# A change to a kernel

A Trainium2 kernel in Tile. Each change is traced through the code before it is run; then its result is given, and at the end why.

## The inputs

From the reference program:

~~~python
D_MODEL = 1024
BATCH = 1
SEQ = 512
DEPTH = 2
DEC_BATCH = 8
DEC_SEQ = 1
PAST_LEN = 1024
PAGE_SIZE = 128
N_A = DEPTH // 2
N_B = DEPTH - N_A
MEM_TOKENS = 256
MEM_HEADS = 4
MEM_W = D_MODEL // 4
MEM_HD = MEM_W // MEM_HEADS
MIX_MAIN = D_MODEL - MEM_W
RET_HEADS = 6
RET_HD = MIX_MAIN // RET_HEADS
RET_CHUNK = 128
SWA_HEADS = 12
SWA_KV_HEADS = 4
SWA_HD = MIX_MAIN // SWA_HEADS
WINDOW = 128
D_FF = 4 * D_MODEL
EPS = 1e-6
kernel_name = 'yoco_retention_swa_sink_memory_decoder'
F32 = jnp.float32
_drawn_inputs = setup_inputs
def setup_inputs(seed: int = 0) -> dict:
    key = jax.random.key(seed)
    ks = jax.random.split(key, 24)
    nrm = lambda k, shape, s: s * jax.random.normal(k, shape, jnp.float32)
    gain = lambda k, shape: 1.0 + 0.02 * jax.random.normal(k, shape, jnp.float32)
    return {
        'x_prompt': nrm(ks[0], (BATCH, SEQ, D_MODEL), 1.0),
        'x_sample': nrm(ks[1], (DEC_BATCH, DEC_SEQ, D_MODEL), 1.0),
        'cache_mem_k': nrm(ks[2], (DEPTH, DEC_BATCH, MEM_TOKENS, MEM_HEADS, MEM_HD), 1.0),
        'cache_mem_v': nrm(ks[3], (DEPTH, DEC_BATCH, MEM_TOKENS, MEM_HEADS, MEM_HD), 1.0),
        'state_ret': nrm(ks[4], (N_A, DEC_BATCH, RET_HEADS, RET_HD, RET_HD), 0.3),
        'cache_swa_k': nrm(ks[5], (DEC_BATCH, WINDOW, SWA_KV_HEADS, SWA_HD), 1.0),
        'cache_swa_v': nrm(ks[6], (DEC_BATCH, WINDOW, SWA_KV_HEADS, SWA_HD), 1.0),
        'mem_prompt': nrm(ks[7], (BATCH, MEM_TOKENS, D_MODEL), 1.0),
        'norm_mix': gain(ks[8], (DEPTH, D_MODEL)),
        'w_in_a': nrm(ks[9], (N_A, D_MODEL, 4 * MIX_MAIN + MEM_W), D_MODEL ** -0.5),
        'w_out_a': nrm(ks[10], (N_A, MIX_MAIN + MEM_W, D_MODEL), (MIX_MAIN + MEM_W) ** -0.5),
        'w_in_b': nrm(ks[11], (N_B, D_MODEL, MIX_MAIN + MEM_W), D_MODEL ** -0.5),
        'w_out_b': nrm(ks[12], (N_B, MIX_MAIN + MEM_W, D_MODEL), (MIX_MAIN + MEM_W) ** -0.5),
        'attn_sinks': nrm(ks[13], (N_B, SWA_HEADS), 1.0),
        'norm_mem': gain(ks[14], (DEPTH, D_MODEL)),
        'w_mem_kv': nrm(ks[15], (DEPTH, D_MODEL, 2 * MEM_W), D_MODEL ** -0.5),
        'norm_kv': gain(ks[16], (D_MODEL,)),
        'w_kv': nrm(ks[17], (D_MODEL, 2 * SWA_KV_HEADS * SWA_HD), D_MODEL ** -0.5),
        'norm_mlp': gain(ks[18], (DEPTH, D_MODEL)),
        'w_up': nrm(ks[19], (DEPTH, D_MODEL, D_FF), D_MODEL ** -0.5),
        'w_down': nrm(ks[20], (DEPTH, D_FF, D_MODEL), D_FF ** -0.5),
        'norm_final': gain(ks[21], (D_MODEL,)),
    }
def setup_inputs(seed=0):
    import zlib
    import numpy as np
    out = dict(_drawn_inputs(seed))
    spreads = {}
    factors = {'attn_sinks': 2.854, 'norm_mem': 2.773, 'norm_kv': 7.772, 'norm_final': 7.513}
    for name, (base, spread) in spreads.items():
        noise = np.random.default_rng([zlib.crc32(name.encode()), seed]).standard_normal(out[name].shape)
        drawn = base * np.exp(spread * noise) if base else spread * noise
        out[name] = jnp.asarray(drawn.astype(out[name].dtype))
    for name, factor in factors.items():
        out[name] = (out[name] * factor).astype(out[name].dtype)
    return out
~~~

## The kernel

This version passes the check below. Parts that the changes do not touch are left out, as marked.

~~~python
import math
from contextlib import ExitStack, contextmanager
import numpy as np
import concourse.bacc as bacc
import concourse.bass as bass
import concourse.tile as tile
from concourse import mybir
from concourse.bass_utils import run_bass_kernel_spmd
F32 = mybir.dt.float32
F32R = mybir.dt.float32r
I32 = mybir.dt.int32
AF = mybir.ActivationFunctionType
ALU = mybir.AluOpType
AX = mybir.AxisListType
P = 128
D = 1024
KT = D // P
T = 512
NB = 8
TT = T + NB
HALF = TT // 2
MEM = 256
RH = 6
NCH = T // P
SH = 12
FFG = 8
FK = 4
EPS = 1e-6
NEG = -1e30
DK = P ** -0.5
SCALE = 64 ** -0.5
RS = -8192.0
def alibi_slopes(n):
    def pow2(m):
        start = 2.0 ** (-8.0 / m)
        return [start ** (i + 1) for i in range(m)]
    if math.log2(n).is_integer():
        s = pow2(n)
    else:
        c = 2 ** int(math.floor(math.log2(n)))
        s = pow2(c) + pow2(2 * c)[0::2][: n - c]
    return np.asarray(s, np.float32)
SLOPES = alibi_slopes(SH)
LOG_G = np.log1p(-(2.0 ** (-5.0 - np.arange(RH)))).astype(np.float32)
G1 = [float(x) for x in np.exp(LOG_G)]
GC = [float(x) for x in np.exp(np.float32(P) * LOG_G)]
def head_of(blk, half):
    return 6 * (blk // 3) + 3 * half + blk % 3
GAINS = ("mix0", "mix1", "mem0", "mem1", "kv", "mlp0", "mlp1", "final")
def constants():
    idx = np.arange(P, dtype=np.float32)
    diff = idx[None, :] - idx[:, None]
    dec = np.where(diff >= 0, np.exp(np.maximum(diff, 0)[None] * LOG_G[:, None, None]), 0.0)
    wq = np.exp((idx + 1.0)[None, :] * LOG_G[:, None])
    dist = idx[:, None] + P - np.arange(2 * P, dtype=np.float32)[None, :]
    sb = np.zeros((P, P + 1), np.float32)
    msk = np.zeros((P, 2, P), np.float32)
    for j in range(4):
        for h in range(SH):
            sb[32 * j + h] = -SLOPES[h] * (P - np.arange(P + 1, dtype=np.float32))
    for b in range(NB):
        msk[b, b // 4, 32 * (b % 4):32 * (b % 4) + 32] = 1.0
    groups = {
        "c": {"ident": np.eye(P), "ones": np.ones((P, 1))},
        "ca": {"decay": (dec * DK).transpose(1, 0, 2), "wq": np.broadcast_to(wq[None], (P, RH, P)),
               "wk": np.exp((P - 1.0 - idx)[:, None] * LOG_G[None, :]) * DK},
        "cb": {"nd": np.where((dist >= 0) & (dist <= P), -dist, NEG), "sbias": sb, "msk": msk},
    }
    return {g: {n: np.ascontiguousarray(a, np.float32).reshape(P, -1) for n, a in c.items()} for g, c in groups.items()}
CONSTS = constants()
def build(tc, d, o):
    nc = tc.nc
    with ExitStack() as ctx:
        pool = lambda name, bufs, **kw: ctx.enter_context(tc.tile_pool(name=name, bufs=bufs, **kw))
# ... lines 75 to 78 left out
        sp = pool("sp", 2)
        banks = dict(mm=3, ws=2, wt=2, ot=1)
        pp = pool("pp", 1, space=bass.MemoryType.PSUM)
        now = {}
        @contextmanager
        def phase(name, **tags):
            with tc.tile_pool(name=name, bufs=1) as w:
                now["w"], now["tags"] = w, tags
                yield
        def ps(name, role):
            return pp.tile([P, 512], F32, name=name, tag=role, bufs=banks[role])
        def half(name, dt=F32, shape=None):
            return hp.tile(shape or [P, 4, TT], dt, name=name, tag="half")
        def blk(name, shape=None, tag="blk"):
            return now["w"].tile(shape or [P, TT], F32, name=name, tag=tag, bufs=now["tags"][tag])
        def ld(name, shape):
            return blk(name, shape, "ld")
        def small(name, shape, tag=None):
            return sp.tile(shape, F32, name=name, tag=tag or name)
        f = lambda ap: ap.bitcast(F32)
        v2 = lambda ap: ap.rearrange("p (a b) -> p a b", a=2)
        class Pair:
            def __init__(self, name):
                self.name, self.t = name, {}
            def _at(self, part, kt):
                k = part, kt // 4
                if k not in self.t:
                    self.t[k] = half(f"{self.name}{part}{kt // 4}", F32R)
                return self.t[k][:, kt % 4, :]
            def hi(self, kt, sl=slice(0, TT), rows=slice(0, P)):
                return self._at("h", kt)[rows, sl]
            def lo(self, kt, sl=slice(0, TT), rows=slice(0, P)):
                return self._at("l", kt)[rows, sl]
            def put(self, kt, src, sl=slice(0, TT), rows=slice(0, P)):
                nc.scalar.copy(out=self.hi(kt, sl, rows), in_=src)
                nc.vector.tensor_sub(out=self.lo(kt, sl, rows), in0=src, in1=f(self.hi(kt, sl, rows)))
        gains = cp.tile([P, len(GAINS), KT], F32, name="gains")
        sinks = cp.tile([P, SH + 1], F32, name="sinks")
        qdm = cp.tile([P, 2, NB, 32], F32, name="qdm")
        x = [cp.tile([P, TT], F32, name=f"x{i}") for i in range(KT)]
        nc.sync.dma_start(out=gains, in_=d["gains"])
        idle = cp.tile([P, 512], mybir.dt.bfloat16, name="idle")
        nc.vector.memset(idle, 0.0)
        t = ps("idle", "ot")
        for _ in range(10):
# ... lines 124 to 127 left out
        def const(group, get):
            n = sum(a.shape[1] for a in CONSTS[group].values())
            t = get([P, n], F32, name=group)
            nc.sync.dma_start(out=t, in_=d[group])
            out, i = [], 0
            for a in CONSTS[group].values():
                out.append(t[:, i:i + a.shape[1]])
                i += a.shape[1]
            return out
        ident, ones = const("c", cp.tile)
        def gain(name, kt):
            return gains[:, GAINS.index(name), kt:kt + 1]
        def chunk(src, n, name, get=wp.tile):
            raw = wp.tile([P, n], F32, name=f"{name}r", tag="wr")
            wh = get([P, n], F32R, name=f"{name}h", tag="wh")
            wl = get([P, n], F32R, name=f"{name}l", tag="wl")
            def fill(s=slice(0, n)):
                nc.sync.dma_start(out=raw[:, s], in_=src[:, s])
                nc.scalar.copy(out=wh[:, s], in_=raw[:, s])
                nc.vector.tensor_sub(out=wl[:, s], in0=raw[:, s], in1=f(wh[:, s]))
            return (wh, wl), fill
        def weights(*args, **kw):
            w, fill = chunk(*args, **kw)
            fill()
            return w
        halves = [slice(i * HALF, i * HALF + HALF) for i in range(2)]
        def product(t, w, act, b, s, order, nb, k):
            wh, wl = w
            for kt in order:
                ws = slice((kt * nb + b) * P, (kt * nb + b + 1) * P)
                for m, (w, a) in enumerate(((wh, act.hi), (wh, act.lo), (wl, act.hi))):
                    nc.tensor.matmul(t, w[:, ws], a(kt, halves[s]), start=kt == k[0] and m == 0, stop=kt == k[-1] and m == 2)
        def project(src, act, name, order=range(KT), nb=1):
            w = weights(src, len(order) * nb * P, name)
            for b in range(nb):
                for s, ts in enumerate(halves):
                    t = ps(f"{name}{b}{s}", "mm")[:, :HALF]
                    product(t, w, act, b, s, order, nb, order)
                    yield b, ts, t
        def split(a, kt, g):
            nc.scalar.mul(out=a.hi(kt), in_=x[kt], mul=gain(g, kt))
            nc.vector.scalar_tensor_tensor(
                out=a.lo(kt), in0=x[kt], scalar=gain(g, kt), in1=f(a.hi(kt)), op0=ALU.mult, op1=ALU.subtract)
        def split_gain(name, g):
            a = Pair(name)
            for kt in range(KT):
                split(a, kt, g)
            return a
        def rsqrt(out, v):
            n = list(v.shape)
            j, u, t = (small(f"rq{i}", n) for i in "jut")
            nc.vector.tensor_scalar(out=j.bitcast(I32), in0=v.bitcast(I32), scalar1=1, scalar2=None,
                                    op0=ALU.arith_shift_right)
            nc.vector.tensor_scalar(out=u.bitcast(I32), in0=j.bitcast(I32), scalar1=-1.0, scalar2=float(0x5F3759DF),
                                    op0=ALU.mult, op1=ALU.add)
            c = 1.0
            for i in range(3):
# ... lines 185 to 190 left out
        class Rms:
            def __init__(self, n, cw, name, tag):
                self.n, self.cw, self.name, self.tag = n, cw, name, tag
                self.acc = blk(f"{name}acc", [P, n], tag)
            def add(self, kt, src, eng=None):
                sq = self.acc if kt == 0 else blk(f"{self.name}sq{kt}", [P, self.n], self.tag)
                nc.scalar.square(out=sq, in_=src)
                if kt:
                    (eng or (nc.vector if kt == KT - 1 else nc.gpsimd)).tensor_add(out=self.acc, in0=self.acc, in1=sq)
            def finish(self):
                n, cw, name = self.n, self.cw, self.name
                nch = n // cw
                t = ps(f"{name}ms", "ot")
                for i in range(nch):
                    nc.tensor.matmul(t[:cw, i:i + 1], self.acc[:, i * cw:i * cw + cw], ones[:, 0:1], start=True, stop=True)
                v, y = small(f"rv{nch}", [cw, nch]), small(f"ry{nch}", [cw, nch])
                nc.vector.tensor_scalar(out=v, in0=t[:cw, 0:nch], scalar1=1.0 / D, scalar2=EPS, op0=ALU.mult, op1=ALU.add)
                rsqrt(y, v)
                r = rp.tile([P, n], F32, name=f"{name}r", tag="rms")
                per = 512 // cw
                for i in range(0, nch, per):
                    k = min(per, nch - i)
                    t = ps(f"{name}mt{i}", "wt")
                    for m in range(k):
                        nc.tensor.transpose(t[:, m * cw:m * cw + cw], y[:, i + m:i + m + 1].to_broadcast([cw, P]),
                                            ident[:cw, :cw])
                    nc.scalar.copy(out=r[:, i * cw:(i + k) * cw], in_=t[:, :k * cw])
                return y, r
        def rms(name, tag="blk"):
            m = Rms(TT, TT // 5, name, tag)
            for kt in range(KT):
                m.add(kt, x[kt])
            return m
        def evac(out, ts, t, r, scale=1.0):
            nc.vector.scalar_tensor_tensor(out=out[:, ts], in0=t, scalar=scale / RS, in1=r[:, ts], op0=ALU.mult, op1=ALU.mult)
        def normed(m, jobs):
            r = m.finish()[1]
            for out, scale in jobs:
                nc.vector.scalar_tensor_tensor(out=out, in0=out, scalar=scale / RS, in1=r, op0=ALU.mult, op1=ALU.mult)
            return r
        def first(m, jobs):
            for src, act, name, out in jobs:
                for _, ts, t in project(src, act, name):
                    nc.scalar.copy(out=out[:, ts], in_=t)
            return normed(m, [(j[-1], 1.0) for j in jobs])
        def residual(mb, ts, t):
            nc.vector.tensor_add(out=x[mb][:, ts], in0=t, in1=x[mb][:, ts])
        memkv, memx, ca, cb = {}, {}, {}, {}
        def mem_load():
            t = half("memx", shape=[P, KT, MEM])
            nc.sync.dma_start(out=t, in_=d["memT"])
            memx["x"] = [t[:, kt, :] for kt in range(KT)]
        def mem_rms():
            m = Rms(MEM, P, "mem", "qkv")
            for kt in range(KT):
                m.add(kt, memx["x"][kt])
            rt, r = m.finish()
            memx["rt"] = cp.tile([P, 2], F32, name="mem_rt")
            memx["r"] = cp.tile([P, MEM], F32, name="mem_r")
            nc.vector.tensor_scalar(out=memx["rt"], in0=rt, scalar1=1.0 / RS, scalar2=None, op0=ALU.mult)
            nc.vector.tensor_scalar(out=memx["r"], in0=r, scalar1=1.0 / RS, scalar2=None, op0=ALU.mult)
        def mem_kv(l):
            mh = half(f"mh{l}", F32R, [P, KT, MEM])
            ml = half(f"ml{l}", F32R, [P, KT, MEM])
            for kt in range(KT):
                if kt == KT // 2:
                    yield
                g, m = gain(f"mem{l}", kt), memx["x"][kt]
                nc.scalar.mul(out=mh[:, kt, :], in_=m, mul=g)
                nc.vector.scalar_tensor_tensor(
                    out=ml[:, kt, :], in0=m, scalar=g, in1=f(mh[:, kt, :]), op0=ALU.mult, op1=ALU.subtract)
            kT = cp.tile([P, 2, MEM], F32, name=f"memk{l}")
            v = cp.tile([P, 2, MEM], F32, name=f"memv{l}")
            for mb in range(2):
                wh, wl = weights(d["w_mem_kv"][l, mb], KT * P, f"wmk{l}{mb}")
                t = ps(f"memk{l}{mb}", "mm")[:, :MEM]
                for kt in range(KT):
                    ws = slice(kt * P, kt * P + P)
                    for m, (w, a) in enumerate(((wh, mh), (wh, ml), (wl, mh))):
                        nc.tensor.matmul(t, w[:, ws], a[:, kt, :], start=kt == 0 and m == 0, stop=kt == KT - 1 and m == 2)
                nc.vector.tensor_mul(out=kT[:, mb, :], in0=t, in1=memx["r"])
                yield
            for i in range(2):
                wh, wl = weights(d["w_mem_kv"][l, 2 + i], KT * P, f"wmv{l}{i}")
                t = ps(f"memv{l}{i}", "mm")[:, :2 * P].rearrange("p (s e) -> p s e", s=2)
                for s in range(2):
                    ms = slice(s * P, s * P + P)
                    for kt in range(KT):
                        ws = slice(kt * P, kt * P + P)
                        for m, (a, w) in enumerate(((mh, wh), (ml, wh), (mh, wl))):
                            nc.tensor.matmul(t[:, s, :], a[:, kt, ms], w[:, ws],
                                             start=kt == 0 and m == 0, stop=kt == KT - 1 and m == 2)
                for s in range(2):
                    nc.scalar.mul(out=v[:, s, i * P:i * P + P], in_=t[:, s, :], mul=memx["rt"][:, s:s + 1])
                yield
            nc.gpsimd.dma_start(out=o["mem_k"][l], in_=kT)
            nc.gpsimd.dma_start(out=o["mem_v"][l], in_=v)
            memkv[l] = (kT, v)
        def mem_attention(l, qm, out):
            kT, v = memkv[l]
            for bl in range(2):
                for hh in range(2):
                    r = slice(64 * hh, 64 * hh + 64)
                    p = [blk(f"p{l}{bl}{hh}{qp}", [P, 2, MEM], "wp") for qp in range(2)]
                    for qp in range(2):
                        s = ps(f"ms{l}{bl}{hh}{qp}", "ws").rearrange("p (b m) -> p b m", b=2)
                        for b in range(2):
                            q0 = (2 * qp + b) * P
                            nc.tensor.matmul(s[:, b, :], qm[bl][r, q0:q0 + P], kT[r, bl, :], start=True, stop=True)
                        nm, sm, ri = (small(n, [P, 2]) for n in ("nm", "sm", "ri"))
                        nc.vector.tensor_reduce(out=nm, in_=s, axis=AX.X, op=ALU.max, negate=True)
                        for b in range(2):
                            nc.scalar.activation(out=p[qp][:, b, :], in_=s[:, b, :], func=AF.Exp,
                                                 bias=nm[:, b:b + 1], accum_out=sm[:, b:b + 1])
                        nc.vector.reciprocal(out=ri, in_=sm)
                        for b in range(2):
                            pb = p[qp][:, b, :]
                            nc.vector.tensor_scalar(out=pb, in0=pb, scalar1=ri[:, b:b + 1], scalar2=None, op0=ALU.mult)
                    pv = ps(f"mo{l}{bl}{hh}", "ot")
                    for mh in range(2):
                        t = ps(f"mt{l}{bl}{hh}{mh}", "wt")
                        for qb in range(NCH):
                            nc.tensor.transpose(t[:, qb * P:qb * P + P], p[qb // 2][:, qb % 2, mh * P:mh * P + P], ident)
                        pT = blk(f"mpT{l}{bl}{hh}{mh}", [P, T], "wpT")
                        (nc.scalar.copy if mh else nc.vector.tensor_copy)(out=pT, in_=t)
                        nc.tensor.matmul(pv[r, :], v[:, mh, (2 * bl + hh) * 64:(2 * bl + hh) * 64 + 64], pT,
                                         start=mh == 0, stop=mh == 1)
                    out.put(6 + bl, pv[r, :], slice(0, T), r)
                    yield
        def mem_sample(l, qm, out):
            for bl in range(2):
                for hh in range(2):
                    r = slice(64 * hh, 64 * hh + 64)
                    nc.vector.tensor_copy(out=qdm[r, bl, :, 2 * bl + hh], in_=qm[bl][r, T:TT])
            for g in range(2):
                s = ps(f"ss{l}{g}", "ws")[:, 0:MEM]
                for j in range(4):
                    kc = ld(f"kc{l}{g}{j}", [P, 2, MEM])
                    nc.sync.dma_start(out=kc, in_=d["mem_k"][l, :, 4 * g + j])
                    for bl in range(2):
                        nc.tensor.matmul(s[32 * j:32 * j + 32, :], qdm[:, bl, 4 * g + j, :], kc[:, bl, :],
                                         start=bl == 0, stop=bl == 1, tile_position=(0, 32 * j))
                p = blk(f"sp{l}{g}", [P, MEM], "wp")
                nm, sm, ri = (small(n, [P, 1]) for n in ("snm", "ssm", "sri"))
                nc.vector.tensor_reduce(out=nm, in_=s, axis=AX.X, op=ALU.max, negate=True)
                nc.scalar.activation(out=p, in_=s, func=AF.Exp, bias=nm, accum_out=sm)
                nc.vector.reciprocal(out=ri, in_=sm)
                nc.vector.tensor_scalar(out=p, in0=p, scalar1=ri, scalar2=None, op0=ALU.mult)
                t = ps(f"st{l}{g}", "wt")[:, 0:MEM]
                for mh in range(2):
                    nc.tensor.transpose(t[:, mh * P:mh * P + P], p[:, mh * P:mh * P + P], ident)
                pT = blk(f"spT{l}{g}", [P, 2, P], "wpT")
                nc.vector.tensor_copy(out=pT.rearrange("p a b -> p (a b)"), in_=t)
                ov = ps(f"sv{l}{g}", "ot")[:, 0:MEM]
                for j in range(4):
                    vc = ld(f"vc{l}{g}{j}", [P, 2, MEM])
                    nc.sync.dma_start(out=vc, in_=d["mem_v"][l, :, 4 * g + j])
                    for mh in range(2):
                        nc.tensor.matmul(ov[32 * j:32 * j + 32, :], pT[:, mh, 32 * j:32 * j + 32], vc[:, mh, :],
                                         start=mh == 0, stop=mh == 1, tile_position=(0, 32 * j))
                osb = blk(f"so{l}{g}", [P, MEM], "wp")
                nc.scalar.copy(out=osb, in_=ov)
                tv = ps(f"sx{l}{g}", "wt")[:, 0:MEM].rearrange("p (l j c) -> p l j c", l=2, j=4)
                for bl in range(2):
                    nc.tensor.transpose(tv[:, bl], osb[:, bl * P:bl * P + P], ident)
                res = small("mres", [P, 2, 4])
                for bl in range(2):
                    for hh in range(2):
                        r = slice(64 * hh, 64 * hh + 64)
                        nc.vector.tensor_copy(out=res[r, bl, :], in_=tv[r, bl, :, 2 * bl + hh])
                for bl in range(2):
                    out.put(6 + bl, res[:, bl, :], slice(T + 4 * g, T + 4 * g + 4))
                yield
        def retention(h, q, k, v, out):
# ... lines 365 to 367 left out
                t = ps(f"rt{h}{i}", "wt")
# ... lines 369 to 378 left out
            t = ps(f"rs{h}", "ws")
# ... lines 380 to 385 left out
            t = ps(f"rk{h}", "ws")
            for n in range(NCH):
                nc.tensor.matmul(t[:, n * P:n * P + P], ktok[:, n, :], vtok[:, n, :], start=True, stop=True)
            S = blk(f"S{h}", [P, NCH, P], "wpT")
# ... lines 390 to 398 left out
                t = ps(f"rb{h}{g}", "wt").rearrange("p (b e) -> p b e", e=P)
# ... lines 400 to 409 left out
            NG = NCH + 2
# ... lines 411 to 433 left out
            tx, ty = ps(f"rx{h}", "wt"), ps(f"ry{h}", "wt")
# ... lines 435 to 437 left out
            nc.vector.tensor_copy(out=out[:, T:TT].rearrange("p (g j) -> p g j", g=2),
                                  in_=ty[:, 0:2 * P].rearrange("p (g j c) -> p g j c", g=2, j=4)[:, :, :, 0])
        def win_pair(kb, q, kT, vt, out, role):
            for qb in range(NCH):
                qs = slice(qb * P, qb * P + P)
                k0 = 0 if qb else P
                nk = 2 * P - k0
                ks = slice((qb - 1) * P + k0, qb * P + P)
                ot = ps(f"wo{kb}{qb}", "ot")
                for hh in range(2):
                    r = slice(64 * hh, 64 * hh + 64)
                    g = 2 * kb + hh
                    s = [ps(f"ws{g}{qb}{i}", role if i else "ws").rearrange("p (b m) -> p b m", b=2) for i in range(2)]
                    sv = [s[i // 2][:, i % 2, k0:] for i in range(3)]
                    for i in range(3):
                        nc.tensor.matmul(sv[i], q[3 * kb + i][r, qs], kT[r, ks], start=True, stop=True)
                    p = blk(f"wp{g}{qb}", [P, 3, 2 * P], "wp")
                    pv = p[:, :, k0:]
                    hq = 6 * kb + 3 * hh
                    for i in range(3):
                        nc.vector.scalar_tensor_tensor(out=pv[:, i, :], in0=cb["nd"][:, k0:], scalar=float(SLOPES[hq + i]),
                                                       in1=sv[i], op0=ALU.mult, op1=ALU.add)
                    m, nm, sm, es = (small(f"w{i}", [P, 3]) for i in ("m", "nm", "sm", "es"))
                    sk = sinks[:, hq:hq + 3]
                    nc.vector.tensor_reduce(out=m, in_=pv, axis=AX.X, op=ALU.max)
                    nc.vector.tensor_max(out=m, in0=m, in1=sk)
                    nc.vector.tensor_scalar(out=nm, in0=m, scalar1=-1.0, scalar2=None, op0=ALU.mult)
                    nc.vector.tensor_sub(out=es, in0=sk, in1=m)
                    nc.scalar.activation(out=es, in_=es, func=AF.Exp)
                    for i in range(3):
                        nc.scalar.activation(out=pv[:, i, :], in_=pv[:, i, :], func=AF.Exp, bias=nm[:, i:i + 1],
                                             accum_out=sm[:, i:i + 1])
                    nc.vector.tensor_add(out=sm, in0=sm, in1=es)
                    nc.vector.reciprocal(out=sm, in_=sm)
                    for i in range(3):
                        nc.gpsimd.tensor_scalar(out=pv[:, i, :], in0=pv[:, i, :], scalar1=sm[:, i:i + 1], scalar2=None,
                                                op0=ALU.mult)
                    kbs = range(k0 // P, 2)
                    for kk in kbs:
                        t = ps(f"wt{g}{qb}{kk}", "wt")
                        for i in range(3):
                            nc.tensor.transpose(t[:, i * P:i * P + P], p[:, i, kk * P:kk * P + P], ident)
                        pT = blk(f"wpT{g}{qb}{kk}", [P, 3 * P], "wpT")
                        nc.scalar.copy(out=pT, in_=t[:, 0:3 * P])
                        nc.tensor.matmul(ot[r, 0:3 * P], vt[:, qb - 1 + kk, g * 64:g * 64 + 64],
                                         pT, start=kk == k0 // P, stop=kk == 1)
                for i in range(3):
                    out.put(3 * kb + i, ot[:, i * P:i * P + P], qs)
                yield
        def win_sample(q, kT, vs, out):
            for i in range(6):
                for hh in range(2):
# ... lines 490 to 497 left out
            for g in range(2):
                s = ps(f"wss{g}", "ws")[:, 0:P + 1]
# ... lines 500 to 522 left out
                t = ps(f"wst{g}", "wt")
# ... lines 524 to 539 left out
                osb = blk(f"wsosb{g}", [P, MEM], "wp")
                nc.scalar.copy(out=osb, in_=ov)
                tv = ps(f"wsx{g}", "wt")[:, 0:MEM].rearrange("p (l j c) -> p l j c", l=2, j=4)
                for kb in range(2):
                    nc.tensor.transpose(tv[:, kb], osb[:, kb * P:kb * P + P], ident)
                res = small("wres", [P, 6, 4])
                for i in range(6):
                    for hh in range(2):
                        r = slice(64 * hh, 64 * hh + 64)
                        nc.vector.tensor_copy(out=res[r, i, :], in_=tv[r, i // 3, :, head_of(i, hh)])
                for i in range(6):
                    out.put(i, res[:, i, :], slice(T + 4 * g, T + 4 * g + 4))
                yield
        def mlp(l, last):
            a = split_gain(f"f{l}", f"mlp{l}")
            m = rms(f"f{l}")
            r = {}
            side = iter(()) if last else mem_kv(1)
            def up(g):
                hid = Pair(f"hid{l}{g}")
                us = [blk(f"u{l}{g}{mb}s", tag="u") for mb in range(FK)]
                src = lambda mb: (d["w_up"][l, g * FK + mb], a, f"u{l}{g}{mb}")
                if not r:
                    r[0] = first(m, [(*src(mb), us[mb]) for mb in range(2)])
                for mb, u in enumerate(us):
                    if g or mb > 1:
                        for _, ts, t in project(*src(mb)):
                            evac(u, ts, t, r[0])
                    nc.vector.scalar_tensor_tensor(out=u, in0=u, scalar=0.0, in1=u, op0=ALU.max, op1=ALU.mult)
                    hid.put(mb, u)
                if g:
                    next(side, None)
                return hid
            def down(g, hid):
                for n in range(KT // 2):
                    for b, ts, t in project(d["w_down"][l, g, n], hid, f"d{l}{g}{n}", range(FK), 2):
                        residual(2 * n + b, ts, t)
            def down_last(g, hid):
                ws = [weights(d["w_down"][l, g, n], FK * 2 * P, f"d{l}{g}{n}", get=wp.tile if n < 3 else now["w"].tile)
                      for n in range(KT // 2)]
                norm = iter(())
                for s, ts in enumerate(halves):
                    m = Rms(HALF, HALF // 4, f"y{s}", f"y{s}")
                    for mb in range(KT):
                        t = ps(f"d{l}{g}{mb}{s}", "mm")[:, :HALF]
                        product(t, ws[mb // 2], hid, mb % 2, s, range(FK), 2, range(FK))
                        residual(mb, ts, t)
                        m.add(mb, x[mb][:, ts])
                        next(norm, None)
                    steps(norm, 99)
                    norm = final(m, s, ts)
                steps(norm, 99)
            prev = up(0)
            for g in range(1, FFG):
                cur = up(g)
                down(g - 1, prev)
                prev = cur
            (down_last if last else down)(FFG - 1, prev)
        def steps(work, n=1):
            for _ in range(n):
                next(work, None)
        def layer_a():
            orq = [half(f"orq{i}") for i in range(2)]
            oret = [orq[h // 4][:, h % 4, :] for h in range(RH)]
            qm = [orq[1][:, 2 + i, :] for i in range(2)]
            out = Pair("oa")
            def beside():
                yield from mem_kv(0)
                yield from mem_sample(0, qm, out)
                yield from mem_attention(0, qm, out)
            side = beside()
            a = Pair("a")
            nc.gpsimd.memset(qdm, 0.0)
            chunks = [chunk(d["w_in_a"][i], D, f"qm{i}") for i in range(2)]
            acc = {(i, s): ps(f"qm{i}{s}", "ws" if i and s else "mm")[:, :HALF] for i in range(2) for s in range(2)}
            for kt in range(KT):
                if kt % 2 == 0:
                    for _, fill in chunks:
                        fill(slice(kt * P, kt * P + 2 * P))
                nc.sync.dma_start(out=x[kt], in_=d["xT"][:, kt, :])
                split(a, kt, "mix0")
                for (i, s), t in acc.items():
                    product(t, chunks[i][0], a, 0, s, [kt], 1, range(KT))
            m = Rms(TT, TT // 5, "a", "qkv")
            for kt in range(KT):
                m.add(kt, x[kt], nc.vector)
            for (i, s), t in acc.items():
                nc.scalar.copy(out=qm[i][:, halves[s]], in_=t)
            r = normed(m, [(q, SCALE) for q in qm])
            decay, wq, ca["wk"] = const("ca", now["w"].tile)
            ca["decay"] = decay.rearrange("p (h q) -> p h q", h=RH)
            ca["wq"] = wq.rearrange("p (h q) -> p h q", h=RH)
            nc.sync.dma_start(out=sinks, in_=d["sinks"])
            for h in range(RH):
                qkv = [blk(f"{s}{h}", tag="qkv") for s in "qkv"]
                for i in range(3):
                    for _, ts, t in project(d["w_in_a"][2 + 3 * h + i], a, f"qkv{h}{i}"):
                        evac(qkv[i], ts, t, r)
                    if h:
                        steps(side)
                retention(h, *qkv, oret[h])
                if h == 0:
                    mem_load()
                    mem_rms()
            steps(side, 99)
            for h in range(RH):
                gt = blk(f"gt{h}")
                for _, ts, t in project(d["w_in_a"][20 + h], a, f"ga{h}"):
                    evac(gt, ts, t, r, 0.5)
                th = blk(f"th{h}")
                nc.scalar.activation(out=th, in_=gt, func=AF.Tanh)
                nc.vector.scalar_tensor_tensor(out=gt, in0=th, scalar=1.0, in1=gt, op0=ALU.add, op1=ALU.mult)
                nc.vector.tensor_mul(out=gt, in0=gt, in1=oret[h])
                out.put(h, gt)
            for mb in range(KT):
                for _, ts, t in project(d["w_out_a"][mb], out, f"oa{mb}", [6, 7, 0, 1, 2, 3, 4, 5]):
                    residual(mb, ts, t)
        def layer_b():
            kvx = split_gain("kv", "kv")
            b = split_gain("b", "mix1")
            m = rms("b", "wp")
            r = None
            sb = now["w"].tile
            cb["qdw"] = sb([P, 2, NB, 32], F32, name="qdw")
            nc.gpsimd.memset(cb["qdw"], 0.0)
            cb["nd"], cb["sbias"], msk = const("cb", sb)
            cb["msk"] = msk.rearrange("p (g q) -> p g q", g=2)
            qb_ = [half(f"qb{i}") for i in range(2)]
            q = [qb_[i // 4][:, i % 4, :] for i in range(8)]
            qm = q[6:8]
            kvb = half("kvb", shape=[P, 4 * TT])
            kT = [kvb[:, i * TT:(i + 1) * TT] for i in range(2)]
            vt = kvb[:, 2 * TT:2 * TT + NCH * MEM].rearrange("p (n e) -> p n e", n=NCH)
            vT = [blk(f"vT{i}") for i in range(2)]
            src = lambda i: (d["w_kv"][i], kvx, f"kv{i}")
            r = first(m, [(*src(i), kT[i]) for i in range(2)])
            for i in range(2):
                for _, ts, t in project(*src(2 + i)):
                    evac(vT[i], ts, t, r)
            nc.gpsimd.dma_start(out=o["swa_kp"], in_=kvb[:, 0:2 * TT].rearrange("p (i t) -> p i t", i=2)[:, :, T - P:T])
            for n in range(2):
                t = ps(f"vtokp{n}", "wt")
                for m in range(2):
                    for i in range(2):
                        nc.tensor.transpose(t[:, m * MEM + i * P:m * MEM + i * P + P],
                                            vT[i][:, (2 * n + m) * P:(2 * n + m + 1) * P], ident)
                nc.scalar.copy(out=vt[:, 2 * n:2 * n + 2, :].rearrange("p b e -> p (b e)"), in_=t)
            nc.gpsimd.dma_start(out=o["swa_vp"], in_=vt[:, NCH - 1, :])
            vs = small("vs", [P, 2, NB])
            for i in range(2):
                nc.vector.tensor_copy(out=vs[:, i, :], in_=vT[i][:, T:TT])
            out = Pair("ob")
            def project_q(blocks):
                for i in blocks:
                    for _, ts, t in project(d["w_in_b"][i], b, f"qb{i}"):
                        evac(q[i], ts, t, r, SCALE)
            project_q(range(3))
            w0 = win_pair(0, q, kT[0], vt, out, "ws")
            w1 = win_pair(1, q, kT[1], vt, out, "mm")
            ms, ws, ma = mem_sample(1, qm, out), win_sample(q, kT, vs, out), mem_attention(1, qm, out)
            steps(w0, 2)
            project_q(range(6, 8))
            steps(w0, 2)
            project_q(range(3, 6))
            for w in (ms, w1, ma, ws, w1, ma, ms, w1, ma, ws, w1, ma):
                steps(w)
            for mb in range(KT):
                for _, ts, t in project(d["w_out_b"][mb], out, f"ob{mb}"):
                    residual(mb, ts, t)
        def final(m, s, ts):
            r = m.finish()[1]
            y = now["w"].tile([P, KT, HALF], F32, name=f"y{s}", tag="y", bufs=1)
            for kt in range(KT):
                nc.vector.scalar_tensor_tensor(out=y[:, kt], in0=x[kt][:, ts], scalar=gains[:, len(GAINS) - 1, kt:kt + 1], in1=r, op0=ALU.mult, op1=ALU.mult)
                if kt % 4 == 3:
                    nc.sync.dma_start(out=o["yT"][:, kt - 3:kt + 1, ts], in_=y[:, kt - 3:kt + 1])
                yield
        with phase("A", blk=2, qkv=6, wp=2, wpT=2, qw=1, kvs=1, ld=5):
            layer_a()
        with phase("FA", blk=4, u=4):
# ... lines 720 to 724 left out
OUTS = {
    "yT": (P, KT, TT), "ret_p": (P, RH, P), "ret_s": (P, RH, NB, P), "swa_kp": (P, 2, P), "swa_vp": (P, MEM),
    "swa_ks": (P, 2, NB, P), "swa_vs": (P, NB, MEM), "mem_k": (2, P, 2, MEM), "mem_v": (2, P, 2, MEM),
}
def _fm(a):
    return a.T.reshape(-1, P, a.shape[0]).transpose(1, 0, 2)
def _tiles(w, n=P):
    k, m = w.shape
    return w.reshape(k // P, P, m // n, n).transpose(2, 1, 0, 3).reshape(m // n, P, -1)
def kernel(**inputs):
    i = {k: np.asarray(v) for k, v in inputs.items()}
    heads = [head_of(b, s) for b in range(6) for s in range(2)]
    cols = np.concatenate([np.arange(64 * h, 64 * h + 64) for h in heads] + [np.arange(768, 1024)])
    blocks_a = [24, 25] + [j * 6 + h for h in range(RH) for j in range(3)] + list(range(18, 24))
    g = {"mix0": i["norm_mix"][0], "mix1": i["norm_mix"][1], "mem0": i["norm_mem"][0], "mem1": i["norm_mem"][1],
         "kv": i["norm_kv"], "mlp0": i["norm_mlp"][0], "mlp1": i["norm_mlp"][1], "final": i["norm_final"]}
    sinks = np.zeros((P, SH + 1), np.float32)
    sinks[:, :SH] = i["attn_sinks"][0][None]
    for j in range(4):
        sinks[32 * j:32 * j + SH, SH] = i["attn_sinks"][0]
    arrays = {
        **{n: np.concatenate(list(c.values()), axis=1) for n, c in CONSTS.items()},
        "gains": np.stack([g[n].reshape(KT, P) for n in GAINS]).transpose(2, 0, 1),
        "sinks": sinks,
        "xT": np.concatenate([_fm(i["x_prompt"][0]), _fm(i["x_sample"][:, 0])], axis=2),
        "memT": _fm(i["mem_prompt"][0]),
        "w_in_a": _tiles(i["w_in_a"][0])[blocks_a],
        "w_out_a": _tiles(i["w_out_a"][0]),
        "w_in_b": _tiles(i["w_in_b"][0][:, cols]),
        "w_out_b": _tiles(i["w_out_b"][0][cols]),
        "w_kv": _tiles(i["w_kv"]),
        "w_mem_kv": np.stack([_tiles(w) for w in i["w_mem_kv"]]),
        "w_up": np.stack([_tiles(w) for w in i["w_up"]]),
        "w_down": np.stack([np.stack([_tiles(h, 2 * P) for h in np.split(w, FFG)]) for w in i["w_down"]]),
        "mem_k": i["cache_mem_k"].reshape(2, NB, MEM, 2, P).transpose(0, 4, 1, 3, 2),
        "mem_v": i["cache_mem_v"].reshape(2, NB, 2, P, MEM).transpose(0, 3, 1, 2, 4),
        "S0": i["state_ret"][0].transpose(2, 1, 0, 3),
        "swa_k": i["cache_swa_k"].reshape(NB, P, 2, P).transpose(3, 2, 0, 1),
        "swa_v": i["cache_swa_v"].reshape(NB, P, MEM).transpose(1, 0, 2),
    }
    nc = bacc.Bacc("TRN2", target_bir_lowering=False, num_devices=1)
    feed, d, o = {}, {}, {}
    for n, a in arrays.items():
        feed[f"in_{n}"] = np.ascontiguousarray(a)
        d[n] = nc.dram_tensor(f"in_{n}", a.shape, F32, kind="ExternalInput").ap()
    for n, s in OUTS.items():
        o[n] = nc.dram_tensor(f"out_{n}", s, F32, kind="ExternalOutput").ap()
# ... lines 772 to 774 left out
    z = {n: np.asarray(res[f"out_{n}"]) for n in OUTS}
    y = z["yT"].transpose(2, 1, 0).reshape(TT, D)
    return (
        np.ascontiguousarray(y[:T]).reshape(1, T, D),
        np.ascontiguousarray(y[T:]).reshape(NB, 1, D),
        np.ascontiguousarray(z["ret_p"].transpose(1, 0, 2))[None, None],
        np.ascontiguousarray(z["ret_s"].transpose(2, 1, 0, 3))[None],
        np.ascontiguousarray(z["swa_kp"].transpose(2, 1, 0)).reshape(1, P, 4, 64),
        np.ascontiguousarray(z["swa_vp"]).reshape(1, P, 4, 64),
        np.ascontiguousarray(z["swa_ks"].transpose(2, 3, 1, 0)).reshape(NB, P, 4, 64),
        np.ascontiguousarray(z["swa_vs"].transpose(1, 0, 2)).reshape(NB, P, 4, 64),
        np.ascontiguousarray(z["mem_k"].transpose(0, 3, 2, 1)).reshape(2, 1, MEM, 4, 64),
        np.ascontiguousarray(z["mem_v"].transpose(0, 2, 1, 3)).reshape(2, 1, MEM, 4, 64),
    )
~~~

## The check

Each version is built for the chip and then run in the instruction-level simulator with its race detector on. The run must end, and the outputs must be finite and agree with the reference within bounds. A version can fail by a data race, a semaphore race, a deadlock, NaN or inf, wrong values, a read of memory that it has not written, or a refusal by the build. The simulator fills memory that was never written with NaN and refuses most reads of bytes that still belong to an earlier tile. Tile gives a tile its slot at its first write; tiles of one tag take their slots in the order in which the code first writes them, while other ready work may be reordered; a deadlock over slots is found when the kernel is built. The race detector takes semaphore waits and drains, with what follows from them, as order. Queue order serves between TensorE's matmuls and transposes, except in the row-tile case below; on another engine it does not order a compute instruction's write after an earlier compute instruction's read, whatever the distance. It also counts as data races, when nothing orders them, two engines on one PSUM bank and 32-partition quadrant, reads included; two matmuls from different row tiles of one tiling mode into one bank and quadrant; and two Pool instructions in which different Q7 cores both read or both write the same 16 partitions, the cores being counted from each operand's start partition. A wait on an engine's compute instruction covers its earlier compute instructions. Most reads of SBUF or PSUM bytes last written under another tensor's name are refused, padding included.

## Change 1, to the kernel above

~~~diff
--- before.py
+++ after.py
@@ -30,6 +30,8 @@
 DK = P ** -0.5
 SCALE = 64 ** -0.5
 RS = -8192.0
+ORDER_A = "hmhhmhkhkhkhkhshshahahahahhhhhhgggggg"
+ORDER_B = "ksakakakasqqqwwqwqwqSSWWWW"
 def alibi_slopes(n):
     def pow2(m):
         start = 2.0 ** (-8.0 / m)
@@ -228,11 +230,11 @@
             for out, scale in jobs:
                 nc.vector.scalar_tensor_tensor(out=out, in0=out, scalar=scale / RS, in1=r, op0=ALU.mult, op1=ALU.mult)
             return r
-        def first(m, jobs):
+        def first(m, jobs, scale=1.0):
             for src, act, name, out in jobs:
                 for _, ts, t in project(src, act, name):
                     nc.scalar.copy(out=out[:, ts], in_=t)
-            return normed(m, [(j[-1], 1.0) for j in jobs])
+            return normed(m, [(j[-1], scale) for j in jobs])
         def residual(mb, ts, t):
             nc.vector.tensor_add(out=x[mb][:, ts], in0=t, in1=x[mb][:, ts])
         memkv, memx, ca, cb = {}, {}, {}, {}
@@ -270,22 +272,21 @@
                         nc.tensor.matmul(t, w[:, ws], a[:, kt, :], start=kt == 0 and m == 0, stop=kt == KT - 1 and m == 2)
                 nc.vector.tensor_mul(out=kT[:, mb, :], in0=t, in1=memx["r"])
                 yield
+            t = [ps(f"memv{l}{s}", "mm")[:, :MEM] for s in range(2)]
             for i in range(2):
                 wh, wl = weights(d["w_mem_kv"][l, 2 + i], KT * P, f"wmv{l}{i}")
-                t = ps(f"memv{l}{i}", "mm")[:, :2 * P].rearrange("p (s e) -> p s e", s=2)
                 for s in range(2):
                     ms = slice(s * P, s * P + P)
-                    for kt in range(KT):
-                        ws = slice(kt * P, kt * P + P)
+                    for n in range(KT // 2):
+                        kt, ws = KT // 2 * i + n, slice(n * MEM, n * MEM + MEM)
                         for m, (a, w) in enumerate(((mh, wh), (ml, wh), (mh, wl))):
-                            nc.tensor.matmul(t[:, s, :], a[:, kt, ms], w[:, ws],
-                                             start=kt == 0 and m == 0, stop=kt == KT - 1 and m == 2)
-                for s in range(2):
-                    nc.scalar.mul(out=v[:, s, i * P:i * P + P], in_=t[:, s, :], mul=memx["rt"][:, s:s + 1])
-                yield
+                            nc.tensor.matmul(t[s], a[:, kt, ms], w[:, ws], start=kt == 0 and m == 0, stop=kt == KT - 1 and m == 2)
+            for s in range(2):
+                nc.scalar.mul(out=v[:, s, :], in_=t[s], mul=memx["rt"][:, s:s + 1])
             nc.gpsimd.dma_start(out=o["mem_k"][l], in_=kT)
             nc.gpsimd.dma_start(out=o["mem_v"][l], in_=v)
             memkv[l] = (kT, v)
+            yield
         def mem_attention(l, qm, out):
             kT, v = memkv[l]
             for bl in range(2):
@@ -586,28 +587,26 @@
                         residual(mb, ts, t)
                         m.add(mb, x[mb][:, ts])
                         next(norm, None)
-                    steps(norm, 99)
                     norm = final(m, s, ts)
-                steps(norm, 99)
+                for _ in norm:
+                    pass
             prev = up(0)
             for g in range(1, FFG):
                 cur = up(g)
                 down(g - 1, prev)
                 prev = cur
             (down_last if last else down)(FFG - 1, prev)
-        def steps(work, n=1):
-            for _ in range(n):
-                next(work, None)
+        def run(order, **work):
+            for w in order:
+                next(work[w], None)
+            for w in work.values():
+                for _ in w:
+                    pass
         def layer_a():
             orq = [half(f"orq{i}") for i in range(2)]
             oret = [orq[h // 4][:, h % 4, :] for h in range(RH)]
             qm = [orq[1][:, 2 + i, :] for i in range(2)]
             out = Pair("oa")
-            def beside():
-                yield from mem_kv(0)
-                yield from mem_sample(0, qm, out)
-                yield from mem_attention(0, qm, out)
-            side = beside()
             a = Pair("a")
             nc.gpsimd.memset(qdm, 0.0)
             chunks = [chunk(d["w_in_a"][i], D, f"qm{i}") for i in range(2)]
@@ -622,7 +621,7 @@
                     product(t, chunks[i][0], a, 0, s, [kt], 1, range(KT))
             m = Rms(TT, TT // 5, "a", "qkv")
             for kt in range(KT):
-                m.add(kt, x[kt], nc.vector)
+                m.add(kt, x[kt])
             for (i, s), t in acc.items():
                 nc.scalar.copy(out=qm[i][:, halves[s]], in_=t)
             r = normed(m, [(q, SCALE) for q in qm])
@@ -630,19 +629,17 @@
             ca["decay"] = decay.rearrange("p (h q) -> p h q", h=RH)
             ca["wq"] = wq.rearrange("p (h q) -> p h q", h=RH)
             nc.sync.dma_start(out=sinks, in_=d["sinks"])
-            for h in range(RH):
-                qkv = [blk(f"{s}{h}", tag="qkv") for s in "qkv"]
-                for i in range(3):
-                    for _, ts, t in project(d["w_in_a"][2 + 3 * h + i], a, f"qkv{h}{i}"):
-                        evac(qkv[i], ts, t, r)
-                    if h:
-                        steps(side)
-                retention(h, *qkv, oret[h])
-                if h == 0:
-                    mem_load()
-                    mem_rms()
-            steps(side, 99)
-            for h in range(RH):
+            def heads():
+                for h in range(RH):
+                    qkv = [blk(f"{s}{h}", tag="qkv") for s in "qkv"]
+                    for i in range(3):
+                        for _, ts, t in project(d["w_in_a"][2 + 3 * h + i], a, f"qkv{h}{i}"):
+                            evac(qkv[i], ts, t, r)
+                        if i < 2:
+                            yield
+                    retention(h, *qkv, oret[h])
+                    yield
+            def gate(h):
                 gt = blk(f"gt{h}")
                 for _, ts, t in project(d["w_in_a"][20 + h], a, f"ga{h}"):
                     evac(gt, ts, t, r, 0.5)
@@ -651,6 +648,13 @@
                 nc.vector.scalar_tensor_tensor(out=gt, in0=th, scalar=1.0, in1=gt, op0=ALU.add, op1=ALU.mult)
                 nc.vector.tensor_mul(out=gt, in0=gt, in1=oret[h])
                 out.put(h, gt)
+            def memory():
+                mem_load()
+                yield
+                mem_rms()
+                yield
+            run(ORDER_A, h=heads(), g=(gate(h) for h in range(RH)), m=memory(), k=mem_kv(0),
+                s=mem_sample(0, qm, out), a=mem_attention(0, qm, out))
             for mb in range(KT):
                 for _, ts, t in project(d["w_out_a"][mb], out, f"oa{mb}", [6, 7, 0, 1, 2, 3, 4, 5]):
                     residual(mb, ts, t)
@@ -671,38 +675,32 @@
             kT = [kvb[:, i * TT:(i + 1) * TT] for i in range(2)]
             vt = kvb[:, 2 * TT:2 * TT + NCH * MEM].rearrange("p (n e) -> p n e", n=NCH)
             vT = [blk(f"vT{i}") for i in range(2)]
-            src = lambda i: (d["w_kv"][i], kvx, f"kv{i}")
-            r = first(m, [(*src(i), kT[i]) for i in range(2)])
-            for i in range(2):
-                for _, ts, t in project(*src(2 + i)):
-                    evac(vT[i], ts, t, r)
-            nc.gpsimd.dma_start(out=o["swa_kp"], in_=kvb[:, 0:2 * TT].rearrange("p (i t) -> p i t", i=2)[:, :, T - P:T])
-            for n in range(2):
-                t = ps(f"vtokp{n}", "wt")
-                for m in range(2):
+            vs = small("vs", [P, 2, NB])
+            out = Pair("ob")
+            def project_kv(i):
+                for _, ts, t in project(d["w_kv"][i], kvx, f"kv{i}"):
+                    evac((kT + vT)[i], ts, t, r)
+                if i == 1:
+                    nc.gpsimd.dma_start(out=o["swa_kp"],
+                                        in_=kvb[:, 0:2 * TT].rearrange("p (i t) -> p i t", i=2)[:, :, T - P:T])
+                if i == 3:
+                    for n in range(2):
+                        t = ps(f"vtokp{n}", "wt")
+                        for m in range(2):
+                            for i in range(2):
+                                nc.tensor.transpose(t[:, m * MEM + i * P:m * MEM + i * P + P],
+                                                    vT[i][:, (2 * n + m) * P:(2 * n + m + 1) * P], ident)
+                        nc.scalar.copy(out=vt[:, 2 * n:2 * n + 2, :].rearrange("p b e -> p (b e)"), in_=t)
+                    nc.gpsimd.dma_start(out=o["swa_vp"], in_=vt[:, NCH - 1, :])
                     for i in range(2):
-                        nc.tensor.transpose(t[:, m * MEM + i * P:m * MEM + i * P + P],
-                                            vT[i][:, (2 * n + m) * P:(2 * n + m + 1) * P], ident)
-                nc.scalar.copy(out=vt[:, 2 * n:2 * n + 2, :].rearrange("p b e -> p (b e)"), in_=t)
-            nc.gpsimd.dma_start(out=o["swa_vp"], in_=vt[:, NCH - 1, :])
-            vs = small("vs", [P, 2, NB])
-            for i in range(2):
-                nc.vector.tensor_copy(out=vs[:, i, :], in_=vT[i][:, T:TT])
-            out = Pair("ob")
-            def project_q(blocks):
-                for i in blocks:
-                    for _, ts, t in project(d["w_in_b"][i], b, f"qb{i}"):
-                        evac(q[i], ts, t, r, SCALE)
-            project_q(range(3))
-            w0 = win_pair(0, q, kT[0], vt, out, "ws")
-            w1 = win_pair(1, q, kT[1], vt, out, "mm")
-            ms, ws, ma = mem_sample(1, qm, out), win_sample(q, kT, vs, out), mem_attention(1, qm, out)
-            steps(w0, 2)
-            project_q(range(6, 8))
-            steps(w0, 2)
-            project_q(range(3, 6))
-            for w in (ms, w1, ma, ws, w1, ma, ms, w1, ma, ws, w1, ma):
-                steps(w)
+                        nc.vector.tensor_copy(out=vs[:, i, :], in_=vT[i][:, T:TT])
+            def project_q(i):
+                for _, ts, t in project(d["w_in_b"][i], b, f"qb{i}"):
+                    evac(q[i], ts, t, r, SCALE)
+            r = first(m, [(d["w_in_b"][6 + i], b, f"qb{6 + i}", qm[i]) for i in range(2)], SCALE)
+            run(ORDER_B, k=(project_kv(i) for i in range(4)), q=(project_q(i) for i in range(6)),
+                w=win_pair(0, q, kT[0], vt, out, "ws"), W=win_pair(1, q, kT[1], vt, out, "ws"),
+                s=mem_sample(1, qm, out), S=win_sample(q, kT, vs, out), a=mem_attention(1, qm, out))
             for mb in range(KT):
                 for _, ts, t in project(d["w_out_b"][mb], out, f"ob{mb}"):
                     residual(mb, ts, t)
@@ -753,7 +751,8 @@
         "w_in_b": _tiles(i["w_in_b"][0][:, cols]),
         "w_out_b": _tiles(i["w_out_b"][0][cols]),
         "w_kv": _tiles(i["w_kv"]),
-        "w_mem_kv": np.stack([_tiles(w) for w in i["w_mem_kv"]]),
+        "w_mem_kv": np.stack([np.concatenate([_tiles(w[:, :MEM]), *(_tiles(h, MEM) for h in np.split(w[:, MEM:], 2))])
+                              for w in i["w_mem_kv"]]),
         "w_up": np.stack([_tiles(w) for w in i["w_up"]]),
         "w_down": np.stack([np.stack([_tiles(h, 2 * P) for h in np.split(w, FFG)]) for w in i["w_down"]]),
         "mem_k": i["cache_mem_k"].reshape(2, NB, MEM, 2, P).transpose(0, 4, 1, 3, 2),
~~~

### Trace

1. Hunks in order.
 - Two strings `ORDER_A`, `ORDER_B`.
 - `first` takes `scale`.
 - `mem_kv`: the V half uses two "mm" tiles `t[s]`, K split in two halves by `i`, one yield at the end instead of two.
 - `down_last`: `steps(norm, 99)` inside the loop goes; the tail becomes a `for`.
 - `steps` becomes `run`; `beside` goes.
 - Layer A: `m.add` uses the default engine (Pool for kt 1..6); heads, gates and memory work become generators; `memx` ("half") is loaded earlier.
 - Layer B: the first projection is now qm from `b`; kv moves to `project_kv`; memory work starts before kv ends; W uses "ws" instead of "mm".
 - Host: `w_mem_kv` is repacked for V.

2. Host packing. A layer's `w` is [1024, 512]. `_tiles(w[:, :256])` gives (2, 128, 1024), as before. `np.split(w[:, 256:], 2)` cuts rows into two [512, 256]; `_tiles(h, 256)` reshapes to (4,128,1,256), transposes to (1,128,4,256), and gives (1,128,1024). The concatenation is (4,128,1024), so the DRAM shape is unchanged. Device side: `kt, ws = KT // 2 * i + n, slice(n * MEM, n * MEM + MEM)`. For i=0, n=0: kt=0, columns 0..255, rows 0..127. For i=0, n=3: kt=3, columns 768..1023. For i=1, n=3: kt=7, rows 512+384.. = 896... The row block of the weights equals the kt of `a[:, kt, ms]` every time.

3. V accumulation. Does the `start` of `t[1]` clear the bits of `t[0]` while that group is open? The Trainium skill's PSUM page says a first matmul clears the whole bank on its quadrants. But `ps` gives each tile [P, 512] F32, a bank of its own, so the two groups lie in two banks. Start fires at i=0, n=0, m=0 and stop at i=1, n=3, m=2, once per s. "mm" has 3 buffers and no yield lies between the halves, so two held tiles leave no waiting circle. `v[:, s, :]` is [128, 256], as is `t[s]`; columns 0..255 keep the old order. ScalarE reads PSUM legally.

4. Yields of `mem_kv`: after kt=3, after mb=0, after mb=1, at the end: 4. `memkv[l]` is set before the fourth. ORDER_A has four k before the first a, so `kT, v = memkv[l]` finds its key. In `mlp(0)`, `next(side, None)` runs for g=1..7, seven times, which is enough; layer B finds `memkv[1]`.

5. `final` in `down_last`. Is some of y0 lost without the drain? At s=1 `next(norm, None)` runs for 8 values of mb. The first call does `finish` and kt=0, the eighth does kt=7 with its DMA and yields. All is issued. y1 is exhausted by `for _ in norm`. Arguments m, s, ts are bound at the call. No printed line still calls `steps`.

6. ORDER_A for h. `heads` yields three times per head: 18. The string holds "hmhhmh" (4), "khkhkhkh" (4), "shsh" (2), "ahahahah" (4), then at least four further h before the g's, so 18 is reached before the first `gate`. An extra h only meets the default of `next`. So `oret[5]` is written by `retention` before `gate(5)` reads it. The m's: `mem_load` after head 0's first step, `mem_rms` after the third h, which is after `retention(0)`. That puts `mem_rms` where it was, so the "qkv" first-write order is q0, k0, v0, memacc, memsq.., q1. The k's begin after `mem_rms`, so `memx["r"]` exists.

7. Half slots in layer A. First writes: a (4), orq1, memx, orq0, mh0, ml0, oah1, oal1: 11; then oah0, oal0. The pool's count is in the omitted lines 75 to 78. The passing code bounds it: at its gates a (4), orq (2), memx and out (4) are all live, so at least 11. With 11, oah0 waits for ml0 or mh0, both released when `mem_kv(0)` ends, which needs nothing of the gates. No circle.

8. Rms "a" on Pool. `tensor_add` on two SBUF fp32 tiles is legal there and other `rms` calls use it. All operands start at partition 0, so each Q7 core keeps its own 16 partitions. Tile tracks the acc chain and the hand-over to VectorE at kt=7.

9. ORDER_B: k 4, s 2, a 4, q 6, w 4, S 2, W 4. Sequence: k s a k a k a k a s q q q w w q w q w q S S W W W W. w needs q[0..2], kT[0], vt: all four k and three q precede. S and W come after the sixth q and after `vs`. s and a need `qm`, written by `first(..., SCALE)`: copy, then times SCALE/RS times r, which equals `evac` with SCALE. `r` is assigned before any `project_kv` runs, and the closure sees that value. Inside `project_kv` the inner `for i` rebinds i only after the test `if i == 3:` is taken.

10. Half slots in layer B: is there a deadlock from out being written while kvx and b live? First writes: kvx (4), b (4), qb1, kvb, obh1 = 11; obl1 would be the 12th. With exactly 11 it waits for kvx. The release of kvx needs the matmuls of `project_kv(1..3)`. These need weight slots, "mm" banks, kvb and vT, none of which `mem_sample` or `mem_attention` takes; their tags are ws, wt, ot, wp, wpT, ld and small ones. A blocked lo write holds "ot", then "wpT" and "wt", so the `vtokp` transposes may be held. They follow the last read of kvx and read only vT. Blocked work is passed over by ready work, so kv3 finishes and four slots return: obl1, qb0, obh0, obl0. Live then: b 4, qb1, kvb, qb0, out 4 = 11. It fits.

11. `kvb`, `vs`, outputs. `swa_kp` goes out at i==1, after both kT evacs; `swa_vp` after both vt copies. Tile orders those DMAs on their writers. vT lies in "blk", which mem work does not use.

12. W with "ws": `s` is then two "ws" tiles, exactly what w0 uses with its 2 buffers. hh=1 reaches those banks only after VectorE has read hh=0's scores, so row tiles 0 and 64 do not overlap in one bank. The omitted parts of `retention` and `win_sample` still run whole between yields or in their old steps.

13. Weighing. No fault was met. The riskiest access is `out.put(6 + bl, ...)` in the early `mem_sample(1)`, asking for half slots while kvx and b live. It is closed by `project_kv` reading kvx through "mm" banks and weight slots alone. The repacked V weights close by kt = 4i + n. The forecast is a pass, the remaining doubt being the unseen pool sizes.

Verdict before the run: it passes the check (chance of passing: 88 in 100).

### Result

The version passed the check.

## Why change 1 passed

A near version read memory that it had not written, or went out of bounds:

~~~text
RuntimeError: Attempt to read data for sbuf tensor orq1_106 (id: 20) accessed memory that's uninitialized
~~~

From that version to this one:

~~~diff
--- before.py
+++ after.py
@@ -31,5 +31,5 @@
 SCALE = 64 ** -0.5
 RS = -8192.0
-ORDER_A = "hmhhmhkhkhkhkhshshahahahahhhgggggg"
+ORDER_A = "hmhhmhkhkhkhkhshshahahahahhhhhhgggggg"
 ORDER_B = "ksakakakasqqqwwqwqwqSSWWWW"
 def alibi_slopes(n):
~~~

The easiest place to break is layer A's hand-written order. `heads()` yields twice in each head and once after `retention(h, *qkv, oret[h])`, so 18 `h` steps finish six heads. `run` calls `next(work[w], None)` letter by letter and drains the leftovers only after the string ends, so any missing `h` step is issued after the `g` steps. `gate(h)` reads `oret[h]` in `nc.vector.tensor_mul(out=gt, in0=gt, in1=oret[h])`.

The passing `ORDER_A` holds at least 18 `h` letters before its first `g`, and a surplus one meets the `None` default. The near version differs only in having fewer `h` there. Head 5 is then unfinished when the gates are issued, and its retention falls to the drain. `oret[5]` is `orq[1][:, 1, :]`, part of the tensor `orq1` that the message names as uninitialized. The reader is likely `gate(5)`; the message names the tensor, not the instruction.

The rule comes from the code and the message: Tile can order a read only after a write already issued, and here the write was issued after the read.

On a chip. No chip run of this version is shown, and a pass in the simulator leaves that open.

The trace in hindsight. The forecast was right, and step 6 decided it: four, four, two and four `h` letters, then at least four more, reach 18 before the first `gate`. That is the count the near version misses. Recounted: `mem_kv` yields 4 times; the 8 `next(norm, None)` calls at the second half meet 8 yields of `final`; `ORDER_B` gives 4 k, 2 s, 4 a, 6 q, 4 w, 2 S and 4 W.

Steps 7 and 10 rest on a lower bound of 11 half slots, since the pool's size is left out; the pass settles that no slot deadlock arises. Step 10 also leans on ready work passing blocked work. Step 12 takes the left-out parts of `retention` and `win_sample` as unaffected.

To carry over. Where a change replaces nested loops by a string that steps generators, count the yields each producer needs and check that the string spends them all before the first letter whose generator reads the product; a drain at the end comes too late.
